# A change to a kernel

A Trainium2 kernel in Tile. Each change is traced through the code before it is run; then its result is given, and at the end why.

## The inputs

From the reference program:

~~~python
D_MODEL = 2048
BATCH = 1
SEQ = 256
DEPTH = 1
D_FF = 5632
EPS = 1e-6
SSM_WIDTH = 1024
SSM_GROUP = 16
SSM_GROUPS = SSM_WIDTH // SSM_GROUP
SSM_STATE = 64
DT_MIN = 1e-3
DT_MAX = 1e-1
N_HEADS = 16
N_KV = 4
HEADS_PER_KV = N_HEADS // N_KV
HEAD_DIM = 64
CMP_LEN = 32
CMP_STRIDE = 16
CMP_HID = 256
SEL_BLOCK = 64
N_SEL = 16
WINDOW = 512
Q_BLOCK = 128
SEL_FORCE = 1e4
NEG_INF = -1e30
N_BUCKETS = 32
MAX_DIST = 1024
Q_COLS = N_HEADS * HEAD_DIM
KV_COLS = N_KV * HEAD_DIM
NSA_GATE_COLS = 3 * N_HEADS
IN_COLS = SSM_WIDTH + Q_COLS + 6 * KV_COLS + NSA_GATE_COLS + 2 * D_MODEL
kernel_name = "hybrid_s5_nsa_macaron_block"
~~~

The reference program's inputs, by name, type and shape:

~~~text
x: float32 [1, 256, 2048]
ffn1_pre_g: float32 [1, 2048]
ffn1_w_gate: float32 [1, 2048, 5632]
ffn1_w_up: float32 [1, 2048, 5632]
ffn1_w_down: float32 [1, 5632, 2048]
ffn1_post_g: float32 [1, 2048]
mix_pre_g: float32 [1, 2048]
w_in: float32 [1, 2048, 7728]
ssm_a_re: float32 [1, 64, 64]
ssm_a_im: float32 [1, 64, 64]
ssm_log_dt: float32 [1, 64]
ssm_b_re: float32 [1, 64, 64, 16]
ssm_b_im: float32 [1, 64, 64, 16]
ssm_c_re: float32 [1, 64, 16, 64]
ssm_c_im: float32 [1, 64, 16, 64]
ssm_d: float32 [1, 1024]
ssm_glu_w1: float32 [1, 1024, 2048]
ssm_glu_w2: float32 [1, 1024, 2048]
cmp_pos: float32 [1, 32, 64]
cmp_k_w1: float32 [1, 2048, 256]
cmp_k_w2: float32 [1, 256, 64]
cmp_v_w1: float32 [1, 2048, 256]
cmp_v_w2: float32 [1, 256, 64]
nsa_w_o: float32 [1, 1024, 2048]
w_out: float32 [1, 2048, 2048]
mix_post_g: float32 [1, 2048]
ffn2_pre_g: float32 [1, 2048]
ffn2_w_gate: float32 [1, 2048, 5632]
ffn2_w_up: float32 [1, 2048, 5632]
ffn2_w_down: float32 [1, 5632, 2048]
ffn2_post_g: float32 [1, 2048]
rel_bias: float32 [32, 16]
~~~

## The kernel

This version passes the check below. Parts that the changes do not touch are left out, as marked.

~~~python
import math
import numpy as np
import concourse.bass as bass
import concourse.tile as tile
from concourse import bacc, mybir
from concourse.bass_utils import run_bass_kernel_spmd
F32 = mybir.dt.float32
F32R = mybir.dt.float32r
I32 = mybir.dt.int32
AF = mybir.ActivationFunctionType
ALU = mybir.AluOpType
AX = mybir.AxisListType
PSUM = bass.MemoryType.PSUM
DRAM = bass.MemoryType.DRAM
D = 2048
DFF = 5632
NT = 2
KD = D // 128
NBD = D // 512
KF = DFF // 128
NBF = DFF // 512
NQ = 8
EPS = 1e-6
NEG = -1e30
RAW_BUFS = 4
SPLIT_BUFS = 4
AHEAD = 2
SCAN_ENGINE = lambda nc: nc.gpsimd
WORK_BUFS = 12
MAGIC = 12582912.0
LN2_HI = 0.693359375
LN2_LO = -2.12194440e-4
# ... lines 33 to 35 left out
GELU_C = math.sqrt(2.0 / math.pi)
BUCKET_STARTS = list(range(16)) + [16, 21, 27, 35, 46, 59, 77, 99, 128, 166, 216, 256]
class Stream:
    def __init__(self, tc, pool, items):
        self.nc = tc.nc
        self.pool = pool
        self.items = items
        self.raw = {}
        self.parts = {}
        self.alloc = {}
        self.pos = 0
        self.loaded = 0
        self.split = 0
    def load(self, n):
        while self.loaded < min(self.split + RAW_BUFS, n, len(self.items)):
            ap, k, c, _ = self.items[self.loaded]
            t = self.pool.tile([128, 1024], F32, name="raw", tag="raw", bufs=RAW_BUFS)
            self.nc.sync.dma_start(t[:, : k * c], ap)
            self.raw[self.loaded] = t[:, : k * c].rearrange("p (k c) -> p k c", k=k)
            self.loaded += 1
    def _split(self):
        nc = self.nc
        i = self.split
        ap, k, c, group = self.items[i]
        if group is None:
            hl = [self.pool.tile([128, 1024], F32R, name=n, tag=n, bufs=SPLIT_BUFS) for n in ("hi", "lo")]
        elif group in self.alloc:
            t = self.alloc[group]()
            hl = [t[:, :1024], t[:, 1024:]]
        else:
            return False
        r = self.raw.pop(i)
        h, l = (x[:, : k * c].rearrange("p (k c) -> p k c", k=k) for x in hl)
        nc.scalar.activation(h, r, AF.Copy)
        nc.vector.tensor_tensor(l, r, h.bitcast(F32), op=ALU.subtract)
        self.parts[i] = (h, l)
        self.split += 1
        return True
    def next(self):
        i = self.pos
        self.pos += 1
        while self.split < min(i + AHEAD + 1, len(self.items)):
            self.load(i + RAW_BUFS + AHEAD + 1)
            if not self._split():
                break
        self.load(i + RAW_BUFS + AHEAD + 1)
        return self.parts.pop(i)
def body(tc, a):
    from contextlib import ExitStack
    nc = tc.nc
    V, S, G, T = nc.vector, nc.scalar, nc.gpsimd, nc.tensor
    es = ExitStack()
    cp = es.enter_context(tc.tile_pool(name="const", bufs=1))
    st = es.enter_context(tc.tile_pool(name="stage", bufs=4))
    ap_ = es.enter_context(tc.tile_pool(name="act", bufs=1))
    wk = es.enter_context(tc.tile_pool(name="work", bufs=WORK_BUFS))
    dp = es.enter_context(tc.tile_pool(name="scratch", bufs=1, space=DRAM))
    ps = es.enter_context(tc.tile_pool(name="acc", bufs=4, space=PSUM))
    tp = es.enter_context(tc.tile_pool(name="tp", bufs=2, space=PSUM))
    xp = es.enter_context(tc.tile_pool(name="xp", bufs=2, space=PSUM))
    def work(dt=F32):
        return wk.tile([128, 512], dt, name="wk", tag="wk")
    ident = cp.tile([128, 128], F32, name="ident")
    G.memset(ident, 1.0)
    G.affine_select(out=ident, in_=ident, compare_op=ALU.is_equal, fill=0.0, base=0,
                    pattern=[[-1, 128]], channel_multiplier=1)
    mhalf = cp.tile([128, 1], F32, name="mhalf")
    V.memset(mhalf, -0.5)
    items = []
    def queue(ap, first=None, last=None, n=None, k=2, c=512):
        n = ap.shape[0] if n is None else n
        for i in range(n):
            group = first if i < 8 else last if i >= n - 8 else None
            items.append((ap[i], k, c, group))
    queue(a["ffn1_gu"], first="f1")
    queue(a["ffn1_d"], last="l1")
    queue(a["w_in"][0:56], first="f2")
    items.append((a["w_gate"], KD, 48, None))
    queue(a["w_in"][56:])
    queue(a["w_mix"])
    queue(a["w_out"], last="l2")
    queue(a["ffn2_gu"], first="f3")
    queue(a["ffn2_d"], last="l3")
    stream = Stream(tc, st, items)
    xs = [[None] * 4 for _ in range(NT)]
    def load_x(t):
        for c in range(4):
            xs[t][c] = work()
            nc.sync.dma_start(xs[t][c], a["x"][t * 128:(t + 1) * 128, c * 512:(c + 1) * 512])
    load_x(0)
    gains = cp.tile([128, 3, KD], F32, name="gains")
# ... lines 127 to 131 left out
    def pump(n=1):
        for _ in range(n):
            if background:
                background.pop(0)()
    def block(lhs, nk, width=512, tick=None, held=0, between=None):
        acc = [ps.tile([128, 512], F32, name="acc", tag="acc") for _ in range(NT)]
        def products(parts, kk, t):
            wh, wl = parts
            for k in range(wh.shape[1]):
                lh, ll = lhs(t, kk + k)
                o = acc[t][:, :width]
                T.matmul(o, lh, wh[:, k, :], start=kk + k == 0, stop=False)
                T.matmul(o, lh, wl[:, k, :], start=False, stop=False)
                T.matmul(o, ll, wh[:, k, :], start=False, stop=kk + k == nk - 1)
        kk = 0
        kept = []
        while kk < nk:
            parts = stream.next()
            if kk < nk - held:
                for t in range(NT):
                    products(parts, kk, t)
            else:
                products(parts, kk, 0)
                kept.append((parts, kk))
            kk += parts[0].shape[1]
            if tick is not None:
                tick(kk)
        if held:
            if between is not None:
                between(acc)
            for parts, k0 in kept:
                products(parts, k0, 1)
        return acc
    def keep(name):
        pool = tc.tile_pool(name=name, bufs=1, reuse_waits="tile")
        pl = pool.__enter__()
        stream.alloc[name] = lambda: pl.tile([128, 2048], F32R, name="kept", tag="kept", bufs=8)
        return pool
    def transpose4(src, cols=128, n=4):
        p = tp.tile([128, n, 128], F32, name="tp", tag="tp")
        for k in range(n):
            T.transpose(p[:, k, :], src[:, k * cols:(k + 1) * cols], ident)
        return p
    act_h = [None] * NT
    act_l = [None] * NT
    def new_act(t):
        act_h[t] = ap_.tile([128, KD, 128], F32R, name=f"ah{t}", tag=f"ah{t}")
        act_l[t] = ap_.tile([128, KD, 128], F32R, name=f"al{t}", tag=f"al{t}")
    def act(t, kk):
        return act_h[t][:, kk, :], act_l[t][:, kk, :]
    def to_act(nat, t, c, gain):
        p = transpose4(nat)
        if gain is None:
            s = slice(4 * c, 4 * c + 4)
            S.activation(act_h[t][:, s, :], p, AF.Copy, scale=0.25)
            V.scalar_tensor_tensor(act_l[t][:, s, :], p, 0.25, act_h[t][:, s, :].bitcast(F32),
                                   op0=ALU.mult, op1=ALU.subtract)
            return
        for k in range(4):
            kk = 4 * c + k
            g = gains[:, gain, kk:kk + 1]
            S.activation(act_h[t][:, kk, :], p[:, k, :], AF.Copy, scale=g)
            V.scalar_tensor_tensor(act_l[t][:, kk, :], p[:, k, :], g, act_h[t][:, kk, :].bitcast(F32),
                                   op0=ALU.mult, op1=ALU.subtract)
    def square_sum(src, dst):
        j = work()
        S.activation(j, src, AF.Square, accum_out=dst)
    def rms_factor(sums, half, nm):
        f = 4.0 if half else 1.0
        s1 = cp.tile([128, 1], F32, name=nm + "s", tag=nm + "s")
        r = cp.tile([128, 1], F32, name=nm, tag=nm)
        V.tensor_reduce(s1, sums, axis=AX.X, op=ALU.add)
        V.tensor_scalar(s1, s1, f / D, f * EPS, op0=ALU.mult, op1=ALU.add)
        G.tensor_tensor(r, s1, mhalf, op=ALU.pow)
        return r
    def stats(nm):
        return [cp.tile([128, 4], F32, name=f"{nm}{t}", tag=f"{nm}{t}") for t in range(NT)]
    class Post:
        def __init__(self, gain_ap, half, resid, dst, nxt, nm):
            self.g, self.half, self.resid, self.dst, self.nxt, self.nm = gain_ap, half, resid, dst, nxt, nm
            self.ss = stats("po" + nm)
            self.tmp = [[None] * 4 for _ in range(NT)]
            self.r = [None] * NT
            self.rn = [None] * NT
            self.ssn = stats("pr" + nm)
        def gain(self, nb):
            self.gb = work()
            nc.sync.dma_start(self.gb, self.g[0:1, nb * 512:(nb + 1) * 512].partition_broadcast(128))
        def take(self, acc, nb, t):
            square_sum(acc[t], self.ss[t][:, nb:nb + 1])
            self.tmp[t][nb] = work()
            V.tensor_tensor(self.tmp[t][nb], acc[t], self.gb, op=ALU.mult)
        def steps(self, t):
            if self.nxt is not None:
                new_act(t)
            self.r[t] = rms_factor(self.ss[t], self.half, f"rp{self.nm}{t}")
            for c in range(4):
                res = work()
                rs = slice(t * 128, (t + 1) * 128)
                cs = slice(c * 512, (c + 1) * 512)
                nc.sync.dma_start(res, self.resid[rs, cs])
                h = self.tmp[t][c]
                V.scalar_tensor_tensor(h, h, self.r[t], res, op0=ALU.mult, op1=ALU.add)
                nc.sync.dma_start(self.dst[rs, cs], h)
                if self.nxt is not None:
                    to_act(h, t, c, self.nxt)
                    square_sum(h, self.ssn[t][:, c:c + 1])
                yield
            if self.nxt is not None:
                self.rn[t] = rms_factor(self.ssn[t], False, f"rn{self.nm}{t}")
    def run(gen):
        for _ in gen:
            pass
    def project(lhs, nk, post, tick=None):
        for nb in range(NBD):
            post.gain(nb)
            if nb < NBD - 1:
                acc = block(lhs, nk, tick=tick)
                post.take(acc, nb, 0)
                post.take(acc, nb, 1)
            else:
                def between(acc):
                    post.take(acc, nb, 0)
                    run(post.steps(0))
                acc = block(lhs, nk, tick=tick, held=16, between=between)
                post.take(acc, nb, 1)
        return post.steps(1)
    def first_block(name, gen):
        pool = keep(name)
        def tick(kk):
            next(gen, None)
        acc = block(act, KD, held=KD, tick=tick, between=lambda acc: run(gen))
        pool.__exit__(None, None, None)
        return acc
    def ffn(name, rr, gen, post, last, tables=False):
        g0 = first_block(name, gen)
        pools = []
        def open_pool(nm):
            pools.append(tc.tile_pool(name=nm, bufs=1, reuse_waits="tile"))
            return pools[-1].__enter__()
        hp = first_pool = open_pool("hTa")
        pre = [None]
        if tables:
            pre[0] = tc.tile_pool(name="pre", bufs=1, reuse_waits="tile")
            s5_tables(pre[0].__enter__())
        hT = []
        pend = []
        def tick(kk):
            if kk == 8 and pend:
                pend.pop()()
            pump()
        def finish(nb, hs):
            def f():
# ... lines 285 to 290 left out
                x = hp.tile([128, NT, 2, 4, 128], F32R, name="hT", tag="hT", bufs=3 if nb >= 8 else 8)
                hT.append(x)
                for t in range(NT):
                    p = transpose4(hs[t])
                    S.activation(x[:, t, 0], p, AF.Copy)
                    V.tensor_tensor(x[:, t, 1], p, x[:, t, 0].bitcast(F32), op=ALU.subtract)
            return f
        for nb in range(NBF):
            g = g0 if nb == 0 else block(act, KD, tick=tick)
            u = block(act, KD, tick=lambda kk: pump())
            hs = []
            for t in range(NT):
                sg = work()
                h = work()
                S.activation(sg, g[t], AF.Silu, scale=rr(t))
                V.scalar_tensor_tensor(h, u[t], rr(t), sg, op0=ALU.mult, op1=ALU.mult)
                hs.append(h)
            pend.append(finish(nb, hs))
        def lhs(t, kk):
            x = hT[kk // 4]
            return x[:, t, 0, kk % 4, :], x[:, t, 1, kk % 4, :]
        stream.alloc[last] = lambda: first_pool.tile(
            [128, NT, 2, 4, 128], F32R, name="hT", tag="hT", bufs=8).rearrange("p t h k c -> p (t h k c)")
        gen2 = project(lhs, KF, post, tick=tick)
        for p in reversed(pools):
            p.__exit__(None, None, None)
        return gen2
    ar = cp.tile([128, 32], F32, name="ar")
    ai2 = cp.tile([128, 2, 32], F32, name="ai2")
    cor = cp.tile([128, 32], F32, name="cor")
    coi2 = cp.tile([128, 2, 32], F32, name="coi2")
    a4r2 = cp.tile([128, 2, 32], F32, name="a4r2")
    a4i2 = cp.tile([128, 2, 32], F32, name="a4i2")
    def s5_params():
        w = work().rearrange("p (a b) -> p a b", b=32)
        w2 = work().rearrange("p (a b) -> p a b", b=32)
        nc.scalar.dma_start(w[:, 0:3, :], a["ssm_p"])
        ts = V.tensor_scalar
# ... lines 329 to 363 left out
        S.activation(t2, t3, AF.Sin, scale=0.5)
# ... lines 365 to 387 left out
        for step in range(2):
            orr = yr if step == 0 else a4r2[:, 0, :]
            oi = yi if step == 0 else a4i2[:, 1, :]
            tt(t0, xr, xr, op=ALU.mult)
            tt(t1, xi, xi, op=ALU.mult)
# ... lines 393 to 398 left out
    def bc(x, ct, two):
        x = x[:, :, 4 * ct:4 * ct + 4] if two else x[:, 4 * ct:4 * ct + 4].unsqueeze(1).to_broadcast([128, 2, 4])
        return x.unsqueeze(3).to_broadcast([128, 2, 4, 32])
    in_dram = dp.tile([8, 128, 1024], F32, name="s5in")
    out_dram = dp.tile([8, 128, 1536], F32, name="s5out")
    def s5_tables(sp_):
        dsk = sp_.tile([128, 8], F32, name="dsk")
        nc.scalar.dma_start(dsk, a["ssm_d"])
        hzs = [sp_.tile([128, 4, 128], F32, name=f"hz{i}") for i in range(2)]
        for z in hzs:
            G.memset(z, 0.0)
        t12 = sp_.tile([128, 2, 2, 4, 32], F32, name="t12")
        t1, t2 = t12[:, 0], t12[:, 1]
        state = {}
        def loads(ct):
            for nm in ("b", "c"):
                w = sp_.tile([128, 2, 4, 32], F32, name="ld", tag="ld" + nm, bufs=1)
                nc.scalar.dma_start(w.rearrange("p r q c -> p (r q c)"), a["ssm_" + nm][ct])
                state[nm] = w
            state["bd"] = sp_.tile([128, 2, 4, 4, 32], F32, name="bd")
            state["gb"] = sp_.tile([128, 2, 4, 5, 32], F32, name="gb")
            b0, bd, gb = state["b"], state["bd"], state["gb"]
            V.tensor_tensor(t1, b0, bc(cor, ct, False), op=ALU.mult)
            V.tensor_tensor(t2, b0[:, ::-1], bc(coi2, ct, True), op=ALU.mult)
            V.tensor_tensor(bd[:, :, :, 3, :], t1, t2, op=ALU.add)
            V.tensor_copy(gb[:, 0, :, 0, :], state["c"][:, 0])
            V.tensor_scalar(gb[:, 1, :, 0, :], state["c"][:, 1], -1.0, None, op0=ALU.mult)
        def b_power(ct, j):
            bd = state["bd"]
            src = bd[:, :, :, j + 1, :]
            V.tensor_tensor(t1, src, bc(ar, ct, False), op=ALU.mult)
            V.tensor_tensor(t2, src[:, ::-1], bc(ai2, ct, True), op=ALU.mult)
            V.tensor_tensor(bd[:, :, :, j, :], t1, t2, op=ALU.add)
        def c_power(ct, k):
            gb = state["gb"]
            src = gb[:, :, :, k - 1, :]
            V.tensor_tensor(t1, src, bc(ar, ct, False), op=ALU.mult)
            V.tensor_tensor(t2, src[:, ::-1], bc(ai2, ct, True), op=ALU.mult)
            V.tensor_tensor(gb[:, :, :, k, :], t1, t2, op=ALU.subtract)
        def into(ct):
            bt = sp_.tile([128, 2, 512], F32, name="bt")
            for r in range(2):
                p = transpose4(state["bd"][:, r].rearrange("p q j c -> p (q j c)"))
                S.activation(bt[:, r], p, AF.Copy)
            nc.scalar.dma_start(in_dram[ct], bt.rearrange("p r s -> p (r s)"))
        def out_of(ct):
            bd, gb = state["bd"], state["gb"]
            hz = hzs[ct % 2]
            hp = xp.tile([128, 4, 32], F32, name="xp", tag="xp")
            for q in range(4):
                for r in range(2):
                    T.matmul(hp[32 * q:32 * q + 32], bd[:, r, q, 3, :],
                             gb[:, r, q, 0:4, :], start=r == 0, stop=r == 1, tile_position=(0, 32 * q))
            for q in range(4):
                V.tensor_copy(hz[32 * q:32 * q + 32, :, 32 * q:32 * q + 32], hp[32 * q:32 * q + 32])
            V.scalar_tensor_tensor(hz[:, 0, :], ident, dsk[:, ct:ct + 1], hz[:, 0, :],
                                   op0=ALU.mult, op1=ALU.add)
            od = out_dram[ct].rearrange("p (r q k) -> p r q k", r=3, q=4)
            for r in range(2):
                nc.scalar.dma_start(od[:, r], gb[:, r, :, 1:5, :].rearrange("p q k c -> p q (k c)"))
            nc.scalar.dma_start(od[:, 2], hz)
        background.append(s5_params)
        background.append(bias_table)
        for ct in range(8):
            background.append(lambda ct=ct: loads(ct))
            for j in (2, 1, 0):
                background.append(lambda ct=ct, j=j: b_power(ct, j))
            background.append(lambda ct=ct: into(ct))
            for k in range(1, 5):
                background.append(lambda ct=ct, k=k: c_power(ct, k))
            background.append(lambda ct=ct: out_of(ct))
    rb_one = dp.tile([16, 384], F32, name="rb_one")
    rb_dram = dp.tile([128, 16 * 384], F32, name="rb")
    def bias_table():
        w = work()
        w2 = work()
        nc.scalar.dma_start(w[:16, :32], a["rel_bias"])
        r = w2[:16, :384]
# ... lines 477 to 484 left out
    h1 = dp.tile([256, D], F32, name="h1")
    h2 = dp.tile([256, D], F32, name="h2")
    sig_dram = dp.tile([2 * 256, D], F32, name="sig")
    def mixer(name, rr, gen, post, last):
        acc0 = first_block(name, gen)
        es_mix = ExitStack()
        mp = es_mix.enter_context(tc.tile_pool(name="mix", bufs=1, reuse_waits="tile"))
        yth = mp.tile([128, 8, 256], F32R, name="yth")
        ytl = mp.tile([128, 8, 256], F32R, name="ytl")
        qT = mp.tile([128, NQ, 256], F32, name="qT")
        kT = mp.tile([128, 2, 2, 256], F32, name="kT")
        vN = mp.tile([128, NT, 512], F32, name="vN")
        kvc = mp.tile([128, 2, 4, 128], F32, name="kvc")
        gates = [mp.tile([128, 48], F32, name=f"gates{t}") for t in range(NT)]
        def tick(kk):
            pump()
        def natural(acc, t):
            w = work()
            S.activation(w, acc[t], AF.Copy, scale=rr(t))
            return w
        ssm = tc.tile_pool(name="ssm", bufs=1, reuse_waits="tile")
        sm = ssm.__enter__()
        uT = sm.tile([128, 8, 4, 64], F32, name="uT")
        urel = sm.tile([128, 8, 4, 64], F32, name="urel")
        st8 = sm.tile([128, 65, 2, 32], F32, name="st8")
        G.memset(st8[:, 0, :, :], 0.0)
        for b in range(2):
            acc = acc0 if b == 0 else block(act, KD)
            for t in range(NT):
                p = transpose4(natural(acc, t))
                S.activation(uT[:, 4 * b:4 * b + 4, :, 32 * t:32 * t + 32],
                             p.rearrange("p c (n j) -> p c j n", j=4), AF.Copy)
            for j in range(4):
                for q in range(4):
                    o = urel[32 * j:32 * j + 32, 4 * b:4 * b + 4, q, :]
                    x = uT[32 * q:32 * q + 32, 4 * b:4 * b + 4, j, :]
                    if b == 0:
                        G.tensor_copy(o, x)
                    else:
                        S.activation(o, x, AF.Copy)
        def table(src, n):
            w = sm.tile([128, 1536], F32, name="tab", tag="tab", bufs=2)
            nc.scalar.dma_start(w[:, :n], src)
            return w
        def s5_in(ct):
            bt = table(in_dram[ct], 1024)[:, :1024].rearrange("p (r q s) -> p r q s", r=2, q=4)
            sp = xp.tile([128, 2, 4, 64], F32, name="xp", tag="xp")
            for r in range(2):
                for q in range(4):
                    T.matmul(sp[:, r, q, :], bt[:, r, q, :], urel[:, ct, q, :], start=True, stop=True)
            S.activation(st8[:, 1:65, :, 4 * ct:4 * ct + 4].rearrange("p n r q -> p r q n"), sp, AF.Copy)
        def scan(n0, n1):
            for n in range(n0, n1):
                w = sm.tile([128, 2, 2, 32], F32, name="sc", tag="sc", bufs=2)
                x = st8[:, n]
                y = st8[:, n + 1]
                E = SCAN_ENGINE(nc)
                E.tensor_tensor(w[:, 0], x, a4r2, op=ALU.mult)
                E.tensor_tensor(w[:, 1], x[:, ::-1], a4i2, op=ALU.mult)
                E.tensor_tensor(y, y, w[:, 0], op=ALU.add)
                E.tensor_tensor(y, y, w[:, 1], op=ALU.add)
        def s5_out(ct):
            tab = table(out_dram[ct], 1536).rearrange("p (r q k) -> p r q k", r=3, q=4)
            yp = xp.tile([128, 2, 256], F32, name="xp", tag="xp")
            for q in range(4):
                for r in range(2):
                    T.matmul(yp[:, 0, 64 * q:64 * q + 64], tab[:, r, q, :],
                             st8[:, 0:64, r, 4 * ct + q], start=r == 0, stop=r == 1)
            uf = uT[:, ct].rearrange("p j n -> p (j n)")
            for tau in range(4):
                T.matmul(yp[:, 1, 64 * tau:256], tab[:, 2, tau, :], uf[:, 0:256 - 64 * tau],
                         start=tau == 0, stop=tau == 3)
            yw = sm.tile([128, 512], F32, name="yw", tag="yw", bufs=2)
            ys = yw[:, :256].rearrange("p (i n) -> p i n", i=4)
            yf = yw[:, :256]
            y2 = yw[:, 256:]
            for i in range(4):
                for q in range(4):
                    S.activation(ys[32 * q:32 * q + 32, i, :], yp[32 * i:32 * i + 32, 0, 64 * q:64 * q + 64], AF.Copy)
            V.tensor_tensor(yf, yf, yp[:, 1, :], op=ALU.add)
            gelu2(yf, y2)
            oh = yth[:, ct].rearrange("p (n i) -> p i n", i=4)
            ol = ytl[:, ct].rearrange("p (n i) -> p i n", i=4)
            S.activation(oh, ys, AF.Copy, scale=0.5)
            V.scalar_tensor_tensor(ol, ys, 0.5, oh.bitcast(F32), op0=ALU.mult, op1=ALU.subtract)
        def gelu2(y, t):
            S.activation(t, y, AF.Square)
            V.tensor_scalar(t, t, GELU_C * 0.044715, GELU_C, op0=ALU.mult, op1=ALU.add)
            V.tensor_tensor(t, t, y, op=ALU.mult)
            S.activation(t, t, AF.Tanh)
            V.scalar_tensor_tensor(y, t, 1.0, y, op0=ALU.add, op1=ALU.mult)
        for ct in range(8):
            background.append(lambda ct=ct: s5_in(ct))
        for n0 in range(0, 64, 4):
            background.append(lambda n0=n0: scan(n0, n0 + 4))
        for ct in range(8):
            background.append(lambda ct=ct: s5_out(ct))
        acc = block(act, KD, tick=tick)
        for t in range(NT):
            p = transpose4(natural(acc, t))
            S.activation(kT[:, :, :, t * 128:(t + 1) * 128], p.rearrange("p (w a) s -> p w a s", w=2), AF.Copy)
        acc = block(act, KD, tick=tick)
        for t in range(NT):
            S.activation(vN[:, t, :], acc[t], AF.Copy, scale=rr(t))
        acc = block(act, KD, tick=tick)
# ... lines 590 to 604 left out
        acc = block(act, KD, width=48)
# ... lines 606 to 608 left out
        nsa = tc.tile_pool(name="nsa", bufs=1, reuse_waits="tile")
        npl = nsa.__enter__()
        oth = npl.tile([128, NQ, 256], F32R, name="oth")
        otl = npl.tile([128, NQ, 256], F32R, name="otl")
        tb = npl.tile([128, 16, 256], F32, name="tb")
        nc.scalar.dma_start(tb, bass.AP(tensor=rb_dram.tensor, offset=rb_dram.offset + 127,
                                        ap=[[16 * 384 - 1, 128], [384, 16], [1, 256]]))
        t31 = npl.tile([128, 1], F32, name="t31")
        G.memset(t31, 1.0)
        G.affine_select(out=t31, in_=t31, compare_op=ALU.is_ge, fill=0.0, base=-31,
                        pattern=[[0, 1]], channel_multiplier=1)
        pos = npl.tile([128, 16], F32, name="pos")
        nc.scalar.dma_start(pos, a["cmp_pos"])
        w2c = npl.tile([128, 2, 2, 64], F32, name="w2c")
        nc.scalar.dma_start(w2c, a["cmp_w2"])
        hid = npl.tile([128, 2, 2, 4, 32], F32, name="hid")
        G.memset(hid, 0.0)
        kcT = npl.tile([128, 2, 16], F32, name="kcT")
        vcN = npl.tile([128, 64], F32, name="vcN")
        pcT = [npl.tile([128, 4, 128], F32, name=f"pcT{t}") for t in range(NT)]
        def four():
            return npl.tile([128, 1024], F32, name="four", tag="four", bufs=5)
        def compress(w):
            flat = four()[:, :960].rearrange("p (k g i) -> p k g i", k=16, g=4)
            k0 = kvc[:, w]
            src = bass.AP(tensor=k0.tensor, offset=k0.offset, ap=[list(k0.ap[0]), [1, 16], [128, 4], [8, 15]])
            G.tensor_tensor(flat, src, pos.unsqueeze(2).unsqueeze(3).to_broadcast([128, 16, 4, 15]), op=ALU.add)
            hp = xp.tile([128, 2, 4, 15], F32, name="xp", tag="xp")
            ws = []
            for c in range(4):
                wt = four().rearrange("p (k m) -> p k m", k=4)
                nc.scalar.dma_start(wt, a["cmp_w1"][w, c])
                ws.append(wt)
            for m in range(2):
                for kt in range(16):
                    T.matmul(hp[:, m], ws[kt // 4][:, kt % 4, m * 128:m * 128 + 128], flat[:, kt],
                             start=kt == 0, stop=kt == 15)
            hw = npl.tile([128, 512], F32, name="two", tag="two", bufs=1)
            y = hw[:, 0:120].rearrange("p (m g i) -> p m g i", m=2, g=4)
            V.tensor_copy(hw[:, 0:120], hp.rearrange("p m g i -> p (m g i)"))
            gelu2(hw[:, 0:120], hw[:, 128:248])
            for m in range(2):
                V.tensor_scalar(hid[:, w, m, :, 0:15], y[:, m], 0.5, None, op0=ALU.mult)
            if w == 0:
                kp = xp.tile([128, 2, 16], F32, name="xp", tag="xp")
                for hf in range(2):
                    for m in range(2):
                        T.matmul(kp[64 * hf:64 * hf + 64], w2c[:, 0, m, :], hid[:, 0, m, hf::2, 0:16],
                                 start=m == 0, stop=m == 1, tile_position=(0, 64 * hf))
                V.tensor_copy(kcT, kp)
            else:
                vp = xp.tile([128, 64], F32, name="xp", tag="xp")
                for m in range(2):
                    T.matmul(vp, hid[:, 1, m].rearrange("p g i -> p (g i)"), w2c[:, 1, m, :],
                             start=m == 0, stop=m == 1)
                V.tensor_copy(vcN, vp)
        def cmp_branch(t):
            ni = 15 if t else 7
            off = 31 if t else 159
            xw = four()
            pw = xw[:, 512:]
            x = xw[:, :256].rearrange("p (h i) -> p h i", h=16)[:, :, :ni]
            mn = xw[:, 256:272]
            sm_ = xw[:, 272:288]
            for hf in range(2):
                hs = slice(64 * hf, 64 * hf + 64)
                sp = xp.tile([128, 8, 16], F32, name="xp", tag="xp")
# ... lines 676 to 694 left out
        def probs(pr, t, hf):
# ... lines 696 to 700 left out
            sp = xp.tile([128, 2, 256], F32, name="xp", tag="xp")
            if hf == 0:
                pieces[pr, t] = four().rearrange("p (h b s) -> p h b s", h=2, b=2)
            P = pieces[pr, t][:, hf]
            sx = npl.tile([128, 4], F32, name="sx", tag="sx", bufs=4)
# ... lines 706 to 717 left out
        def values(pr, t):
            aa, j = pr // 4, pr % 4
            op = xp.tile([128, 128], F32, name="xp", tag="xp")
            PP = pieces.pop((pr, t))
            pts = four().rearrange("p (h b k s) -> p h b k s", h=2, b=2, k=2)
            for hf in range(2):
                g = 2 * aa + hf
                hs = slice(64 * hf, 64 * hf + 64)
                P = PP[:, hf]
                p = tp.tile([128, 2, 2, 128], F32, name="tp", tag="tp")
# ... lines 728 to 762 left out
        def ylhs(t, kk):
            return yth[:, kk, t * 128:(t + 1) * 128], ytl[:, kk, t * 128:(t + 1) * 128]
        def olhs(t, kk):
            return oth[:, kk, t * 128:(t + 1) * 128], otl[:, kk, t * 128:(t + 1) * 128]
        pend = []
        def tick2(kk):
            if kk == 4 and pend:
                pend.pop()()
        for nb in range(NBD):
# ... lines 772 to 779 left out
            for t in range(NT):
                w = work()
                S.activation(w, z2[t], AF.Tanh, scale=0.5)
                w2.append(w)
            z1 = block(ylhs, 8)
            for t in range(NT):
                V.scalar_tensor_tensor(w2[t], w2[t], 1.0, z1[t], op0=ALU.add, op1=ALU.mult)
                V.scalar_tensor_tensor(w2[t], sg[0, t], 1.0, w2[t], op0=ALU.add, op1=ALU.mult)
            zo = block(olhs, 8)
            for t in range(NT):
                V.scalar_tensor_tensor(sg[1, t], sg[1, t], 1.0, zo[t], op0=ALU.add, op1=ALU.mult)
                V.scalar_tensor_tensor(w2[t], sg[1, t], 2.0, w2[t], op0=ALU.mult, op1=ALU.add)
            def fin(nb=nb, w2=w2):
                for t in range(NT):
                    to_act(w2[t], t, nb, None)
            pend.append(fin)
        pend.pop()()
        nsa.__exit__(None, None, None)
        es_mix.close()
        pool = keep(last)
        gen2 = project(act, KD, post)
        pool.__exit__(None, None, None)
        return gen2
    def rr_half(r, nm):
        h = cp.tile([128, 1], F32, name=nm, tag=nm)
        V.tensor_scalar(h, r, 0.5, None, op0=ALU.mult)
        return h
    ss0 = stats("ss0")
    r0 = [None] * NT
    def first_x(t):
        new_act(t)
        for c in range(4):
            to_act(xs[t][c], t, c, 0)
            yield
        for c in range(4):
            square_sum(xs[t][c], ss0[t][:, c:c + 1])
        r0[t] = rms_factor(ss0[t], False, f"r0{t}")
    run(first_x(0))
    post1 = Post(a["ffn1_post_g"], True, a["x"], h1, 1, "a")
    post2 = Post(a["mix_post_g"], False, h1, h2, 2, "b")
    post3 = Post(a["ffn2_post_g"], True, h2, a["out"], None, "c")
    gen = ffn("f1", lambda t: r0[t], first_x(1), post1, "l1", tables=True)
    gen = mixer("f2", lambda t: post1.rn[t], gen, post2, "l2")
    run(ffn("f3", lambda t: post2.rn[t], gen, post3, "l3"))
    es.close()
def _tiles(w, group=2):
    k, n = w.shape
    w = w.reshape(k // (128 * group), group, 128, n // 512, 512)
    return np.ascontiguousarray(w.transpose(3, 0, 2, 1, 4)).reshape(-1, 128, group * 512)
def _merge(parts, nb):
    parts = [p.reshape(nb, -1, 128, 1024) for p in parts]
    return np.ascontiguousarray(np.concatenate(parts, axis=1)).reshape(-1, 128, 1024)
def _block_diag(x):
    z = np.zeros((8, 2, 64, 4, 2, 16), x.dtype)
    x = x.reshape(8, 4, 2, 64, 16)
    for gp in range(2):
        z[:, gp, :, :, gp, :] = x[:, :, gp].transpose(0, 2, 1, 3)
    return z.reshape(8, 128, 4, 32)
# ... lines 838 to 857 left out
    by = [g * 4 + j for j in range(4) for g in range(4)]
# ... lines 859 to 862 left out
    d["w_out"] = _tiles(f["w_out"])
# ... lines 864 to 879 left out
def kernel(**inputs):
    nc = bacc.Bacc("TRN2", target_bir_lowering=False, num_devices=1)
    arrays = {f"in_{k}": v for k, v in layout(inputs).items()}
    a = {k[3:]: nc.dram_tensor(k, v.shape, mybir.dt.from_np(v.dtype), kind="ExternalInput").ap()
         for k, v in arrays.items()}
    a["out"] = nc.dram_tensor("out", (256, D), F32, kind="ExternalOutput").ap()
    with tile.TileContext(nc, schedule_with_timeline_sim=True) as tc:
        body(tc, a)
    r = run_bass_kernel_spmd(nc, [arrays], core_ids=[0])
    return np.asarray(r.results[0]["out"]).reshape(1, 256, D)
~~~

## The check

Each version is built for the chip and then run in the instruction-level simulator with its race detector on. The run must end, and the outputs must be finite and agree with the reference within bounds. A version can fail by a data race, a semaphore race, a deadlock, NaN or inf, wrong values, a read of memory that it has not written, or a refusal by the build. The simulator fills memory that was never written with NaN and refuses most reads of bytes that still belong to an earlier tile. Tile gives a tile its slot at its first write; tiles of one tag take their slots in the order in which the code first writes them, while other ready work may be reordered; a deadlock over slots is found when the kernel is built.

## Change 1, to the kernel above

~~~diff
--- before.py
+++ after.py
@@ -24,9 +24,10 @@
 NEG = -1e30
 RAW_BUFS = 4
 SPLIT_BUFS = 4
-AHEAD = 2
+AHEAD = 3
 SCAN_ENGINE = lambda nc: nc.gpsimd
-WORK_BUFS = 12
+WORK_BUFS = 15
+ORDER = {3: 1, 4: 2, 5: 3}
 MAGIC = 12582912.0
 LN2_HI = 0.693359375
 LN2_LO = -2.12194440e-4
@@ -81,7 +82,7 @@
         self.load(i + RAW_BUFS + AHEAD + 1)
         return self.parts.pop(i)
 def body(tc, a):
-    from contextlib import ExitStack
+    from contextlib import ExitStack, nullcontext
     nc = tc.nc
     V, S, G, T = nc.vector, nc.scalar, nc.gpsimd, nc.tensor
     es = ExitStack()
@@ -102,20 +103,20 @@
     mhalf = cp.tile([128, 1], F32, name="mhalf")
     V.memset(mhalf, -0.5)
     items = []
-    def queue(ap, first=None, last=None, n=None, k=2, c=512):
-        n = ap.shape[0] if n is None else n
+    def queue(ap, first=None, last=None, held=0):
+        n = ap.shape[0]
         for i in range(n):
-            group = first if i < 8 else last if i >= n - 8 else None
-            items.append((ap[i], k, c, group))
+            group = first if first and SPLIT_BUFS <= i < 8 else last if i >= n - held else None
+            items.append((ap[i], 2, 512, group))
     queue(a["ffn1_gu"], first="f1")
-    queue(a["ffn1_d"], last="l1")
+    queue(a["ffn1_d"], last="l1", held=7)
     queue(a["w_in"][0:56], first="f2")
     items.append((a["w_gate"], KD, 48, None))
     queue(a["w_in"][56:])
     queue(a["w_mix"])
-    queue(a["w_out"], last="l2")
+    queue(a["w_out"], last="l2", held=8)
     queue(a["ffn2_gu"], first="f3")
-    queue(a["ffn2_d"], last="l3")
+    queue(a["ffn2_d"], last="l3", held=7)
     stream = Stream(tc, st, items)
     xs = [[None] * 4 for _ in range(NT)]
     def load_x(t):
@@ -133,7 +134,7 @@
         for _ in range(n):
             if background:
                 background.pop(0)()
-    def block(lhs, nk, width=512, tick=None, held=0, between=None):
+    def block(lhs, nk, width=512, tick=None, held=0, between=None, behind=None):
         acc = [ps.tile([128, 512], F32, name="acc", tag="acc") for _ in range(NT)]
         def products(parts, kk, t):
             wh, wl = parts
@@ -159,8 +160,10 @@
         if held:
             if between is not None:
                 between(acc)
-            for parts, k0 in kept:
-                products(parts, k0, 1)
+            for n, (parts, k0) in enumerate(kept):
+                ins = behind(n) if behind is not None else None
+                with tc.issue_after(ins) if ins is not None else nullcontext():
+                    products(parts, k0, 1)
         return acc
     def keep(name):
         pool = tc.tile_pool(name=name, bufs=1, reuse_waits="tile")
@@ -170,8 +173,9 @@
     def transpose4(src, cols=128, n=4):
         p = tp.tile([128, n, 128], F32, name="tp", tag="tp")
         for k in range(n):
-            T.transpose(p[:, k, :], src[:, k * cols:(k + 1) * cols], ident)
+            last_transpose[0] = T.transpose(p[:, k, :], src[:, k * cols:(k + 1) * cols], ident).ins
         return p
+    last_transpose = [None]
     act_h = [None] * NT
     act_l = [None] * NT
     def new_act(t):
@@ -211,8 +215,10 @@
             self.g, self.half, self.resid, self.dst, self.nxt, self.nm = gain_ap, half, resid, dst, nxt, nm
             self.ss = stats("po" + nm)
             self.tmp = [[None] * 4 for _ in range(NT)]
+            self.res = [[None] * 4 for _ in range(NT)]
             self.r = [None] * NT
             self.rn = [None] * NT
+            self.moved = [[] for _ in range(NT)]
             self.ssn = stats("pr" + nm)
         def gain(self, nb):
             self.gb = work()
@@ -221,28 +227,33 @@
             square_sum(acc[t], self.ss[t][:, nb:nb + 1])
             self.tmp[t][nb] = work()
             V.tensor_tensor(self.tmp[t][nb], acc[t], self.gb, op=ALU.mult)
+        def load_resid(self, t):
+            for c in range(4):
+                self.res[t][c] = work()
+                nc.sync.dma_start(self.res[t][c], self.resid[t * 128:(t + 1) * 128, c * 512:(c + 1) * 512])
         def steps(self, t):
             if self.nxt is not None:
                 new_act(t)
             self.r[t] = rms_factor(self.ss[t], self.half, f"rp{self.nm}{t}")
             for c in range(4):
-                res = work()
+                res = self.res[t][c]
                 rs = slice(t * 128, (t + 1) * 128)
                 cs = slice(c * 512, (c + 1) * 512)
-                nc.sync.dma_start(res, self.resid[rs, cs])
                 h = self.tmp[t][c]
                 V.scalar_tensor_tensor(h, h, self.r[t], res, op0=ALU.mult, op1=ALU.add)
                 nc.sync.dma_start(self.dst[rs, cs], h)
                 if self.nxt is not None:
                     to_act(h, t, c, self.nxt)
-                    square_sum(h, self.ssn[t][:, c:c + 1])
+                    self.moved[t].append(last_transpose[0])
                 yield
             if self.nxt is not None:
+                for c in range(4):
+                    square_sum(self.tmp[t][c], self.ssn[t][:, c:c + 1])
                 self.rn[t] = rms_factor(self.ssn[t], False, f"rn{self.nm}{t}")
     def run(gen):
         for _ in gen:
             pass
-    def project(lhs, nk, post, tick=None):
+    def project(lhs, nk, post, held, tick=None):
         for nb in range(NBD):
             post.gain(nb)
             if nb < NBD - 1:
@@ -250,10 +261,15 @@
                 post.take(acc, nb, 0)
                 post.take(acc, nb, 1)
             else:
+                post.load_resid(0)
                 def between(acc):
                     post.take(acc, nb, 0)
                     run(post.steps(0))
-                acc = block(lhs, nk, tick=tick, held=16, between=between)
+                    post.load_resid(1)
+                def behind(n):
+                    c = ORDER.get(n)
+                    return post.moved[0][c] if c is not None and post.moved[0] else None
+                acc = block(lhs, nk, tick=tick, held=held, between=between, behind=behind)
                 post.take(acc, nb, 1)
         return post.steps(1)
     def first_block(name, gen):
@@ -311,7 +327,7 @@
             return x[:, t, 0, kk % 4, :], x[:, t, 1, kk % 4, :]
         stream.alloc[last] = lambda: first_pool.tile(
             [128, NT, 2, 4, 128], F32R, name="hT", tag="hT", bufs=8).rearrange("p t h k c -> p (t h k c)")
-        gen2 = project(lhs, KF, post, tick=tick)
+        gen2 = project(lhs, KF, post, 14, tick=tick)
         for p in reversed(pools):
             p.__exit__(None, None, None)
         return gen2
@@ -407,6 +423,10 @@
         hzs = [sp_.tile([128, 4, 128], F32, name=f"hz{i}") for i in range(2)]
         for z in hzs:
             G.memset(z, 0.0)
+        fold = sp_.tile([128, 32], F32, name="fold")
+        V.tensor_copy(fold, ident[:, 0:32])
+        for q in range(1, 4):
+            V.tensor_tensor(fold, fold, ident[:, 32 * q:32 * q + 32], op=ALU.add)
         t12 = sp_.tile([128, 2, 2, 4, 32], F32, name="t12")
         t1, t2 = t12[:, 0], t12[:, 1]
         state = {}
@@ -449,10 +469,13 @@
                 for r in range(2):
                     T.matmul(hp[32 * q:32 * q + 32], bd[:, r, q, 3, :],
                              gb[:, r, q, 0:4, :], start=r == 0, stop=r == 1, tile_position=(0, 32 * q))
+            hs = sp_.tile([128, 4, 32], F32, name="hs")
+            V.scalar_tensor_tensor(hs[:, 0, :], fold, dsk[:, ct:ct + 1], hp[:, 0, :], op0=ALU.mult, op1=ALU.add)
+            V.tensor_copy(hs[:, 1:, :], hp[:, 1:, :])
+            hq = hz.rearrange("p q (i c) -> p q i c", i=4)
             for q in range(4):
-                V.tensor_copy(hz[32 * q:32 * q + 32, :, 32 * q:32 * q + 32], hp[32 * q:32 * q + 32])
-            V.scalar_tensor_tensor(hz[:, 0, :], ident, dsk[:, ct:ct + 1], hz[:, 0, :],
-                                   op0=ALU.mult, op1=ALU.add)
+                for j in range(4):
+                    G.tensor_copy(hq[32 * j:32 * j + 32, q, j:, :], hs[32 * q:32 * q + 32, 0:4 - j, :])
             od = out_dram[ct].rearrange("p (r q k) -> p r q k", r=3, q=4)
             for r in range(2):
                 nc.scalar.dma_start(od[:, r], gb[:, r, :, 1:5, :].rearrange("p q k c -> p q (k c)"))
@@ -504,24 +527,21 @@
             return w
         ssm = tc.tile_pool(name="ssm", bufs=1, reuse_waits="tile")
         sm = ssm.__enter__()
-        uT = sm.tile([128, 8, 4, 64], F32, name="uT")
         urel = sm.tile([128, 8, 4, 64], F32, name="urel")
-        st8 = sm.tile([128, 65, 2, 32], F32, name="st8")
-        G.memset(st8[:, 0, :, :], 0.0)
+        st8 = sm.tile([128, 2, 32, 65], F32, name="st8")
+        G.memset(st8[:, :, :, 0], 0.0)
         for b in range(2):
             acc = acc0 if b == 0 else block(act, KD)
             for t in range(NT):
                 p = transpose4(natural(acc, t))
-                S.activation(uT[:, 4 * b:4 * b + 4, :, 32 * t:32 * t + 32],
-                             p.rearrange("p c (n j) -> p c j n", j=4), AF.Copy)
-            for j in range(4):
                 for q in range(4):
-                    o = urel[32 * j:32 * j + 32, 4 * b:4 * b + 4, q, :]
-                    x = uT[32 * q:32 * q + 32, 4 * b:4 * b + 4, j, :]
-                    if b == 0:
-                        G.tensor_copy(o, x)
-                    else:
-                        S.activation(o, x, AF.Copy)
+                    x = p[32 * q:32 * q + 32].rearrange("p c (n j) -> p c j n", j=4)
+                    for j in range(4):
+                        o = urel[32 * j:32 * j + 32, 4 * b:4 * b + 4, q, 32 * t:32 * t + 32]
+                        if j % 2:
+                            V.tensor_copy(o, x[:, :, j, :])
+                        else:
+                            S.activation(o, x[:, :, j, :], AF.Copy)
         def table(src, n):
             w = sm.tile([128, 1536], F32, name="tab", tag="tab", bufs=2)
             nc.scalar.dma_start(w[:, :n], src)
@@ -532,12 +552,12 @@
             for r in range(2):
                 for q in range(4):
                     T.matmul(sp[:, r, q, :], bt[:, r, q, :], urel[:, ct, q, :], start=True, stop=True)
-            S.activation(st8[:, 1:65, :, 4 * ct:4 * ct + 4].rearrange("p n r q -> p r q n"), sp, AF.Copy)
+            S.activation(st8[:, :, 4 * ct:4 * ct + 4, 1:65], sp, AF.Copy)
         def scan(n0, n1):
             for n in range(n0, n1):
                 w = sm.tile([128, 2, 2, 32], F32, name="sc", tag="sc", bufs=2)
-                x = st8[:, n]
-                y = st8[:, n + 1]
+                x = st8[:, :, :, n]
+                y = st8[:, :, :, n + 1]
                 E = SCAN_ENGINE(nc)
                 E.tensor_tensor(w[:, 0], x, a4r2, op=ALU.mult)
                 E.tensor_tensor(w[:, 1], x[:, ::-1], a4i2, op=ALU.mult)
@@ -545,23 +565,19 @@
                 E.tensor_tensor(y, y, w[:, 1], op=ALU.add)
         def s5_out(ct):
             tab = table(out_dram[ct], 1536).rearrange("p (r q k) -> p r q k", r=3, q=4)
-            yp = xp.tile([128, 2, 256], F32, name="xp", tag="xp")
+            yp = xp.tile([128, 256], F32, name="xp", tag="xp")
             for q in range(4):
+                o = yp[:, 64 * q:64 * q + 64]
+                T.matmul(o, tab[:, 2, q, :], urel[:, ct, q, :], start=True, stop=False)
                 for r in range(2):
-                    T.matmul(yp[:, 0, 64 * q:64 * q + 64], tab[:, r, q, :],
-                             st8[:, 0:64, r, 4 * ct + q], start=r == 0, stop=r == 1)
-            uf = uT[:, ct].rearrange("p j n -> p (j n)")
-            for tau in range(4):
-                T.matmul(yp[:, 1, 64 * tau:256], tab[:, 2, tau, :], uf[:, 0:256 - 64 * tau],
-                         start=tau == 0, stop=tau == 3)
+                    T.matmul(o, tab[:, r, q, :], st8[:, r, 4 * ct + q, 0:64], start=False, stop=r == 1)
             yw = sm.tile([128, 512], F32, name="yw", tag="yw", bufs=2)
             ys = yw[:, :256].rearrange("p (i n) -> p i n", i=4)
             yf = yw[:, :256]
             y2 = yw[:, 256:]
             for i in range(4):
                 for q in range(4):
-                    S.activation(ys[32 * q:32 * q + 32, i, :], yp[32 * i:32 * i + 32, 0, 64 * q:64 * q + 64], AF.Copy)
-            V.tensor_tensor(yf, yf, yp[:, 1, :], op=ALU.add)
+                    S.activation(ys[32 * q:32 * q + 32, i, :], yp[32 * i:32 * i + 32, 64 * q:64 * q + 64], AF.Copy)
             gelu2(yf, y2)
             oh = yth[:, ct].rearrange("p (n i) -> p i n", i=4)
             ol = ytl[:, ct].rearrange("p (n i) -> p i n", i=4)
@@ -627,25 +643,24 @@
         vcN = npl.tile([128, 64], F32, name="vcN")
         pcT = [npl.tile([128, 4, 128], F32, name=f"pcT{t}") for t in range(NT)]
         def four():
-            return npl.tile([128, 1024], F32, name="four", tag="four", bufs=5)
+            return npl.tile([128, 1024], F32, name="four", tag="four", bufs=4)
         def compress(w):
             flat = four()[:, :960].rearrange("p (k g i) -> p k g i", k=16, g=4)
             k0 = kvc[:, w]
             src = bass.AP(tensor=k0.tensor, offset=k0.offset, ap=[list(k0.ap[0]), [1, 16], [128, 4], [8, 15]])
             G.tensor_tensor(flat, src, pos.unsqueeze(2).unsqueeze(3).to_broadcast([128, 16, 4, 15]), op=ALU.add)
-            hp = xp.tile([128, 2, 4, 15], F32, name="xp", tag="xp")
-            ws = []
+            hp = [xp.tile([128, 60], F32, name="xp", tag="xp") for _ in range(2)]
             for c in range(4):
                 wt = four().rearrange("p (k m) -> p k m", k=4)
                 nc.scalar.dma_start(wt, a["cmp_w1"][w, c])
-                ws.append(wt)
-            for m in range(2):
-                for kt in range(16):
-                    T.matmul(hp[:, m], ws[kt // 4][:, kt % 4, m * 128:m * 128 + 128], flat[:, kt],
-                             start=kt == 0, stop=kt == 15)
+                for k in range(4):
+                    for m in range(2):
+                        T.matmul(hp[m], wt[:, k, m * 128:m * 128 + 128], flat[:, 4 * c + k],
+                                 start=c == 0 and k == 0, stop=c == 3 and k == 3)
             hw = npl.tile([128, 512], F32, name="two", tag="two", bufs=1)
             y = hw[:, 0:120].rearrange("p (m g i) -> p m g i", m=2, g=4)
-            V.tensor_copy(hw[:, 0:120], hp.rearrange("p m g i -> p (m g i)"))
+            for m in range(2):
+                V.tensor_copy(hw[:, 60 * m:60 * m + 60], hp[m])
             gelu2(hw[:, 0:120], hw[:, 128:248])
             for m in range(2):
                 V.tensor_scalar(hid[:, w, m, :, 0:15], y[:, m], 0.5, None, op0=ALU.mult)
@@ -797,7 +812,7 @@
         nsa.__exit__(None, None, None)
         es_mix.close()
         pool = keep(last)
-        gen2 = project(act, KD, post)
+        gen2 = project(act, KD, post, 16)
         pool.__exit__(None, None, None)
         return gen2
     def rr_half(r, nm):
~~~

### Trace

1. The diff, in order.
 - Constants: `AHEAD` 3, `WORK_BUFS` 15, `ORDER`.
 - `queue`: groups `first` for i = 4..7 and `last` for the last `held` items.
 - `block`: `behind` with `tc.issue_after`. `transpose4`: stores `.ins`.
 - `Post`: `load_resid`, `moved`, square sums moved after the four yields. `project`: `held` of 14 or 16.
 - `s5_tables`: new `fold`, `hs`; `hz` becomes [32j+c, q, (i c)].
 - `mixer`: `uT` removed, `urel` written from PSUM, `st8` is [128, 2, 32, 65], `yp` is [128, 256].
 - `four` has 4 slots; `compress` uses two `xp` tiles.

2. Ring `hi`/`lo`, 4 slots, in `first_block`. All 8 items are kept for t=1. Items 0..3 hold the four slots; 4..7 take `kept` tiles. At `next` for i=5 the loop splits item 8, whose first write must wait. Does what frees slot 0 wait on item 8? Slot 0 is freed by `products(parts, 0, 1)`, which needs `act_h[1]` from `gen`: transposes, ScalarE copies and VectorE work on tiles that are not `hi` or `lo`. Item 8's split is written earlier in the code, but other ready work may be scheduled around it. Items 9 and 10 queue behind 8 only. The raw ring holds 8..11 meanwhile, and items 0..7 need no more raw tiles. No cycle.

3. Stage boundaries. At a stage's last item, `self.split < i + 4` reaches items 0, 1, 2 of the next stage; these now have group None and split into the ring. Item 4, the first with a group, is reached at `next` of item 1, after `keep(name)`. Every item popped from `parts` has been split. In steady state one item in use plus three ahead is 4 slots.

4. `held` for l1: KF = 44, so `kk < 30` runs both tiles; 30, 32, .., 42 are 7 kept items, matching `held=7`. Their storage is `hT` slots of `first_pool`, 8 deep, holding chunks 0..7. Chunk 6 covers kk 24..27, done for both t before kk=30; chunk 7 (28..31) keeps its slot. Seven tiles fit seven freed slots. For l2, 16 of 16 gives 8 items and 8 `kept` buffers.

5. `issue_after`. `behind(3)` gives `moved[0][1]`, 4 gives [2], 5 gives [3]; `run(post.steps(0))` has appended four entries by then. Can the transposes wait on the t=1 products held behind them? They need `h`, hence `r[0]`, `res` and `acc[0]`, all from t=0. Their evacuation writes the new `ah0`/`al0`, whose old readers in `project(act, ...)` are t=0 products. No cycle. For post3 `moved[0]` is empty and None selects `nullcontext`.

6. Tag `wk`, 15 slots. At the last block: `tmp` 3+3, `gb` 1, `res` 4 make 11; `take(acc, nb, 0)` adds a junk tile and a `tmp`: 13. After `steps(0)`, its `res` and `tmp[0]` are free; `load_resid(1)` finds `tmp[1]` 3, `gb` and its own 4. Then junk and `tmp[1][3]`: at most 10. `steps(1)` reads `res[1]`, loaded in `between`. The delayed square sums read `tmp[t][c]`, still holding h; the fifth `next` of the eight ticks runs them and `rms_factor`, so `rn[1]` exists before use.

7. `fold[p, c]` is 1 where p mod 32 = c: four 32-column slices of `ident` summed. `hs[32q+c, 0, :]` is `fold*dsk + hp`, the old `ident*dsk` on the q block. It has one PSUM input and equal start partitions. `hq[32j.., q, j:, :]` takes `hs[32q.., 0:4-j, :]`: j=0 copies 4 taps, j=3 copies 1 into i=3. Positions i<j keep the memset zero, for both `hz` buffers. GpSimd touches SBUF only; Tile's dependencies order its copies after the memset, `hs` and the previous DMA read.

8. `urel[32j+c, ct, q, n]` is now p[32q+c, ct, 4n+j], the value `uT` used to relay. Shapes are [32, 4, 32] on both sides. ScalarE and VectorE share the bank of `p`, which Tile serializes. All 16 (q, j) and both t cover n = 0..63.

9. `s5_out`: the Toeplitz product with `tab[:, 2, q, :]` over K=(j, cin) gives Σ_j H[i−j]u_j, what the four `tau` products gave. Rows stay (i, c), columns (q, n), so the `ys` copy is right. Could the `start=True` of q=1 slip ahead of q=0's accumulation? The Trainium skill says `first_mm` clears bits over the bank, so that would harm; but all of them write one bank of one tile on TensorE, and Tile keeps queue order for such writes. After q=0 stops, clearing its bits leaves its data.

10. `st8`: state columns 1..64 are written by `s5_in`, column 0 by memset, the scan reads n and writes n+1, and `s5_out` reads 0..63. `x[:, ::-1]` still flips the r axis, now [128, 2, 32].

11. `compress`: `flat` holds one `four` slot and weights rotate through three, each released after its 8 products. Two accumulations interleave in separate `xp` tiles, hence separate banks; both slots are taken and both freed by the copies before `kp` or `vp`. The output is [128, 60] and the moving operand [128, 4, 15]: 60 elements each, in the same order (g, i). Whether the builder compares shapes or counts is not printed. `hw[:, 60*m...]` matches the view `y`. Live `four` tiles in the left-out part of `values` and the probs loop cannot be counted.

12. Space in the nsa phase: work +6144, `four` −4096, so +2048 bytes. Printed tiles: stage 49152, act 32768, work 30720, mix 37248, nsa about 58900, const about 2000 plus roughly 1.2 KB of small padded ones: near 212,000 against about 208 KiB (the Trainium skill's usable figure on the SBUF page). The left-out nsa tiles cannot be added, so the total stays open, with little room. The pre pool gains 640 bytes, to about 21.8 KB, below the 24 KB of the three later `hT` tiles; ssm loses `uT`.

13. No printed line yields a race, a cycle or a wrong index. The open risks are the nsa space and the 60 versus 4×15 output, both build refusals, and the live `four` tiles that step 11 cannot count. The riskiest new access is the wait of item 8 on ring slots held by items 0..3, closed by `products(parts, k0, 1)` needing nothing from item 8. The forecast is a pass.

Verdict before the run: it passes the check (chance of passing: 69 in 100).

### Result

The version passed the check.

## Why change 1 passed

A near version deadlocked:

~~~text
DeadlockException: Deadlock detected!
Tile four_8247 (needed by I-8248, InstDMACopy from kernel.py::640) is waiting for a slot of tag 'four' (without tag= or offset=, a tile's tag is its name) of pool 'nsa' (bufs=4); all of that tag's slots are held by four_8238, four_8241, four_8243, four_8245.
Tile hi_10577 (needed by I-10579, InstActivation from kernel.py::69) is waiting for a slot of tag 'hi' (without tag= or offset=, a tile's tag is its name) of pool 'stage' (bufs=4); all of that tag's slots are held by hi_10499, hi_10517, hi_10541, hi_10559.
[cut]
~~~

From that version to this one (the hunks that bear on the fault; 17 others are left out):

~~~diff
--- before.py
+++ after.py
@@ -634,17 +650,16 @@
             src = bass.AP(tensor=k0.tensor, offset=k0.offset, ap=[list(k0.ap[0]), [1, 16], [128, 4], [8, 15]])
             G.tensor_tensor(flat, src, pos.unsqueeze(2).unsqueeze(3).to_broadcast([128, 16, 4, 15]), op=ALU.add)
-            hp = xp.tile([128, 2, 4, 15], F32, name="xp", tag="xp")
-            ws = []
+            hp = [xp.tile([128, 60], F32, name="xp", tag="xp") for _ in range(2)]
             for c in range(4):
                 wt = four().rearrange("p (k m) -> p k m", k=4)
                 nc.scalar.dma_start(wt, a["cmp_w1"][w, c])
-                ws.append(wt)
-            for m in range(2):
-                for kt in range(16):
-                    T.matmul(hp[:, m], ws[kt // 4][:, kt % 4, m * 128:m * 128 + 128], flat[:, kt],
-                             start=kt == 0, stop=kt == 15)
+                for k in range(4):
+                    for m in range(2):
+                        T.matmul(hp[m], wt[:, k, m * 128:m * 128 + 128], flat[:, 4 * c + k],
+                                 start=c == 0 and k == 0, stop=c == 3 and k == 3)
             hw = npl.tile([128, 512], F32, name="two", tag="two", bufs=1)
             y = hw[:, 0:120].rearrange("p (m g i) -> p m g i", m=2, g=4)
-            V.tensor_copy(hw[:, 0:120], hp.rearrange("p m g i -> p (m g i)"))
+            for m in range(2):
+                V.tensor_copy(hw[:, 60 * m:60 * m + 60], hp[m])
             gelu2(hw[:, 0:120], hw[:, 128:248])
             for m in range(2):
~~~

The tightest place is `compress`. Its tag `four` has `bufs=4`, and `flat` holds one slot until the last product. The near version still collected all four weight tiles in `ws` and ran `for m in range(2)` outside `for kt in range(16)`, so flat plus four weights were live together: five tiles for four slots. The first kernel had the same loop with `bufs=5`, an exact fit.

The message fits this: `four_8247`, needed by an `InstDMACopy`, waits while four earlier `four` tiles hold every slot. By the code these are likely `flat` and weights 0 to 2. Weight 0 is not released until its m=1 products, which come after m=0 has used weight 3. The `hi_10577` wait is likely a consequence.

Here each `wt` is used by its 4 × 2 = 8 products inside its own `c` trip, so weight 3 can take weight 0's slot. That opens two accumulations at once. The Trainium skill's PSUM page says a second `first_mm` in the same bank and quadrant clears the first group's bits; `hp = [xp.tile([128, 60], ...) for _ in range(2)]` gives each its own bank. Both `xp` slots are taken, and the two `V.tensor_copy` free them before `kp` or `vp`.

The deciding rule, from the code and the message: simultaneously live tiles of one tag may not exceed its `bufs`.

On a chip. No chip run of this version is shown, and a pass in the simulator leaves that open.

The trace in hindsight. The forecast was right. Step 11 decided it: `flat` in one slot, weights rotating through three, each released after 8 products, and two banks for the interleaved groups. Step 13 nevertheless named item 8's ring wait as the riskiest place; the near run puts the sharpest one at `four`. The pass settles the doubts of steps 11 and 12: the 60 against 4×15 shapes are accepted, the unseen `four` uses in `probs` and `values` do not deadlock, and the nsa space fits. The `four` count there and the nsa total rested on left-out lines.

To carry over. When a tag's `bufs` is cut, count the tiles live together through the loop that uses them. If the loop is reordered so that tiles retire earlier, check that accumulations now open at once sit in separate PSUM banks.
